# A change to a kernel

A Trainium2 kernel in Tile. Each change is traced through the code before it is run; then its result is given, and at the end why.

## The reference

~~~python
import math
import jax, jax.numpy as jnp
from jax import lax
import numpy as np
D_MODEL = 1024
BATCH = 1
SEQ = 512
DEPTH = 2
FOX_HEADS = 8
FOX_HEAD_DIM = 64
DIFF_HEADS = 4
DIFF_HEAD_DIM = 64
DIFF_V_DIM = 2 * DIFF_HEAD_DIM
FOX_WIDTH = FOX_HEADS * FOX_HEAD_DIM
DIFF_WIDTH = DIFF_HEADS * DIFF_V_DIM
MIX_WIDTH = FOX_WIDTH + DIFF_WIDTH
D_FF = 2816
Q_BLOCK = 128
ROPE_THETA = 10000.0
NORM_EPS = 1e-5
FFN_RES_WEIGHT = 0.5
IN_SPLITS = [FOX_WIDTH, FOX_WIDTH, FOX_WIDTH, FOX_HEADS,
             2 * DIFF_HEADS * DIFF_HEAD_DIM, 2 * DIFF_HEADS * DIFF_HEAD_DIM, DIFF_WIDTH]
IN_COLS = int(sum(IN_SPLITS))
IN_OFFSETS = [int(v) for v in np.cumsum(IN_SPLITS)[:-1]]
kernel_name = "hymba_fox_diffattn_macaron"
def _rmsnorm(x, gain):
    x32 = x.astype(jnp.float32)
    y = x32 * lax.rsqrt(jnp.mean(x32 * x32, axis=-1, keepdims=True) + NORM_EPS)
    return (y * gain.astype(jnp.float32)).astype(x.dtype)
def _swiglu(h, w_gate_up, w_down):
    g, u = jnp.split(h @ w_gate_up, 2, axis=-1)
    return (jax.nn.silu(g) * u) @ w_down
def _rope_tables(seq, dim):
    inv_freq = 1.0 / (ROPE_THETA ** (jnp.arange(0, dim, 2, dtype=jnp.float32) / dim))
    pos = jnp.arange(seq, dtype=jnp.float32)
    freqs = pos[:, None] * inv_freq[None, :]
    emb = jnp.concatenate([freqs, freqs], axis=-1)
    return jnp.cos(emb), jnp.sin(emb)
def _apply_rope(t, cos, sin):
    t32 = t.astype(jnp.float32)
    t1, t2 = jnp.split(t32, 2, axis=-1)
    rot = jnp.concatenate([-t2, t1], axis=-1)
    return (t32 * cos + rot * sin).astype(t.dtype)
def _causal_block_attention(q_f, k_f, v_f, cum_f, q_d, k_d, v_d, lam):
    B, Hf, S, Df = q_f.shape
    Hd, Dh = q_d.shape[1], q_d.shape[-1]
    Dv = v_d.shape[-1]
    nb = S // Q_BLOCK
    qf_blk = jnp.moveaxis(q_f.reshape(B, Hf, nb, Q_BLOCK, Df), 2, 0)
    cf_blk = jnp.moveaxis(cum_f.reshape(B, Hf, nb, Q_BLOCK), 2, 0)
    qd_blk = jnp.moveaxis(q_d.reshape(B, Hd, 2, nb, Q_BLOCK, Dh), 3, 0)
    k_pos = jnp.arange(S)
    scale_f = Df ** -0.5
    scale_d = Dh ** -0.5
    def one_block(args):
        qf, cf, qd, blk = args
        q_pos = blk * Q_BLOCK + jnp.arange(Q_BLOCK)
        causal = k_pos[None, :] <= q_pos[:, None]
        s_f = jnp.einsum('bhqd,bhkd->bhqk', qf, k_f).astype(jnp.float32) * scale_f
        s_f = s_f + cf[..., :, None] - cum_f[..., None, :]
        s_f = jnp.where(causal, s_f, -jnp.inf)
        p_f = jax.nn.softmax(s_f, axis=-1)
        o_f = jnp.einsum('bhqk,bhkd->bhqd', p_f.astype(v_f.dtype), v_f)
        s_d = jnp.einsum('bhcqd,bhckd->bhcqk', qd, k_d).astype(jnp.float32) * scale_d
        s_d = jnp.where(causal, s_d, -jnp.inf)
        p_d = jax.nn.softmax(s_d, axis=-1)
        a_d = p_d[:, :, 0] - lam * p_d[:, :, 1]
        o_d = jnp.einsum('bhqk,bhkd->bhqd', a_d.astype(v_d.dtype), v_d)
        return o_f, o_d
    o_f, o_d = lax.map(one_block, (qf_blk, cf_blk, qd_blk, jnp.arange(nb)))
    o_f = jnp.moveaxis(o_f, 0, 2).reshape(B, Hf, S, Df)
    o_d = jnp.moveaxis(o_d, 0, 2).reshape(B, Hd, S, Dv)
    return o_f, o_d
def _hybrid_mixer(h, w_in, forget_bias, lq1, lk1, lq2, lk2, subln, w_out, lambda_init):
    B, S, _ = h.shape
    proj = h @ w_in
    fq, fk, fv, ff, dq, dk, dv = jnp.split(proj, IN_OFFSETS, axis=-1)
    to_heads_f = lambda t: t.reshape(B, S, FOX_HEADS, FOX_HEAD_DIM).transpose(0, 2, 1, 3)
    q_f, k_f, v_f = to_heads_f(fq), to_heads_f(fk), to_heads_f(fv)
    log_f = jax.nn.log_sigmoid((ff + forget_bias).astype(jnp.float32))
    cum_f = jnp.cumsum(log_f.transpose(0, 2, 1), axis=-1)
    to_heads_d = lambda t: t.reshape(B, S, DIFF_HEADS, 2, DIFF_HEAD_DIM).transpose(0, 2, 3, 1, 4)
    cos, sin = _rope_tables(S, DIFF_HEAD_DIM)
    q_d = _apply_rope(to_heads_d(dq), cos, sin)
    k_d = _apply_rope(to_heads_d(dk), cos, sin)
    v_d = dv.reshape(B, S, DIFF_HEADS, DIFF_V_DIM).transpose(0, 2, 1, 3)
    lam = (jnp.exp(jnp.sum(lq1.astype(jnp.float32) * lk1.astype(jnp.float32)))
           - jnp.exp(jnp.sum(lq2.astype(jnp.float32) * lk2.astype(jnp.float32)))
           + lambda_init)
    o_f, o_d = _causal_block_attention(q_f, k_f, v_f, cum_f, q_d, k_d, v_d, lam)
    o_d = _rmsnorm(o_d, subln) * (1.0 - lambda_init)
    o_f = o_f.transpose(0, 2, 1, 3).reshape(B, S, FOX_WIDTH)
    o_d = o_d.transpose(0, 2, 1, 3).reshape(B, S, DIFF_WIDTH)
    return jnp.concatenate([o_f, o_d], axis=-1) @ w_out
def setup_inputs(seed: int = 0) -> dict:
    key = jax.random.key(seed)
    ks = jax.random.split(key, 20)
    nrm = lambda k, shape, fan_in: jax.random.normal(k, shape, jnp.float32) * fan_in ** -0.5
    gain = lambda k, shape: 1.0 + 0.02 * jax.random.normal(k, shape, jnp.float32)
    return {
        "x": jax.random.normal(ks[0], (BATCH, SEQ, D_MODEL), jnp.float32),
        "ffn1_norm": gain(ks[1], (DEPTH, D_MODEL)),
        "ffn1_w_gate_up": nrm(ks[2], (DEPTH, D_MODEL, 2 * D_FF), D_MODEL),
        "ffn1_w_down": nrm(ks[3], (DEPTH, D_FF, D_MODEL), D_FF),
        "mix_norm": gain(ks[4], (DEPTH, D_MODEL)),
        "w_in": nrm(ks[5], (DEPTH, D_MODEL, IN_COLS), D_MODEL),
        "forget_bias": jax.random.uniform(ks[6], (DEPTH, FOX_HEADS), jnp.float32, 1.0, 4.0),
        "lambda_q1": 0.1 * jax.random.normal(ks[7], (DEPTH, DIFF_HEAD_DIM), jnp.float32),
        "lambda_k1": 0.1 * jax.random.normal(ks[8], (DEPTH, DIFF_HEAD_DIM), jnp.float32),
        "lambda_q2": 0.1 * jax.random.normal(ks[9], (DEPTH, DIFF_HEAD_DIM), jnp.float32),
        "lambda_k2": 0.1 * jax.random.normal(ks[10], (DEPTH, DIFF_HEAD_DIM), jnp.float32),
        "diff_subln": gain(ks[11], (DEPTH, DIFF_V_DIM)),
        "w_out": nrm(ks[12], (DEPTH, MIX_WIDTH, D_MODEL), MIX_WIDTH),
        "ffn2_norm": gain(ks[13], (DEPTH, D_MODEL)),
        "ffn2_w_gate_up": nrm(ks[14], (DEPTH, D_MODEL, 2 * D_FF), D_MODEL),
        "ffn2_w_down": nrm(ks[15], (DEPTH, D_FF, D_MODEL), D_FF),
        "final_norm": gain(ks[16], (D_MODEL,)),
    }
def reference(x, ffn1_norm, ffn1_w_gate_up, ffn1_w_down, mix_norm, w_in, forget_bias,
              lambda_q1, lambda_k1, lambda_q2, lambda_k2, diff_subln, w_out,
              ffn2_norm, ffn2_w_gate_up, ffn2_w_down, final_norm):
    for layer in range(DEPTH):
        lambda_init = 0.8 - 0.6 * math.exp(-0.3 * layer)
        x = x + FFN_RES_WEIGHT * _swiglu(_rmsnorm(x, ffn1_norm[layer]),
                                         ffn1_w_gate_up[layer], ffn1_w_down[layer])
        x = x + _hybrid_mixer(_rmsnorm(x, mix_norm[layer]), w_in[layer], forget_bias[layer],
                              lambda_q1[layer], lambda_k1[layer], lambda_q2[layer],
                              lambda_k2[layer], diff_subln[layer], w_out[layer], lambda_init)
        x = x + FFN_RES_WEIGHT * _swiglu(_rmsnorm(x, ffn2_norm[layer]),
                                         ffn2_w_gate_up[layer], ffn2_w_down[layer])
    return _rmsnorm(x, final_norm)
_drawn_inputs = setup_inputs
def setup_inputs(seed=0):
    import zlib
    import numpy as np
    out = dict(_drawn_inputs(seed))
    spreads = {}
    factors = {'ffn1_norm': 4.097,
     'lambda_q2': 4.713,
     'diff_subln': 16.326,
     'ffn2_norm': 5.817,
     'final_norm': 8.139,
     'mix_norm': 2.762}
    for name, (base, spread) in spreads.items():
        noise = np.random.default_rng([zlib.crc32(name.encode()), seed]).standard_normal(out[name].shape)
        drawn = base * np.exp(spread * noise) if base else spread * noise
        out[name] = __import__('jax').numpy.asarray(drawn.astype(out[name].dtype))
    for name, factor in factors.items():
        out[name] = (out[name] * factor).astype(out[name].dtype)
    return out
~~~

## The kernel

This version passes the check below. Parts that the changes do not touch are left out, as marked.

~~~python
import math
from contextlib import ExitStack
import concourse.bass as bass
import concourse.tile as tile
from concourse import mybir
from concourse._compat import with_exitstack
F32 = mybir.dt.float32
F32R = mybir.dt.float32r
BF16 = mybir.dt.bfloat16
AF = mybir.ActivationFunctionType
ALU = mybir.AluOpType
AX = mybir.AxisListType
P = 128
S = 512
D = 1024
KT = D // P
KP = KT // 2
FF = 2816
DEPTH = 2
FOX_H = 8
DIFF_H = 4
NB = S // P
EPS = 1e-5
WARM = 10
V_BANKS = "aaab"
LAG = 1
LEAD = 70
TARGET = [128, 228, 280, 334, 380, 466, 478, 512, 520, 552, 564, 594, 612]
PARTS_OF = [(256, 512, 512, 512, 512, 512)] + [(512, 512, 256, 512, 512, 512)] * (2 * DEPTH - 1)
BLOCKS = ("11", "12", "21", "22")
B11, B21, B22, T1, T2, T3, T4 = range(7)
XFORM = {"1": B11, "2": B21, "3": B22, "4": T4, "5": T1, "6": T2, "7": T3}
STEADY = "1562734"
FIRST = "1256374"
def rf(t):
    return t.bitcast(F32)
@with_exitstack
def trunk(ctx, tc, xT, x, gains, gain_row, w_gu, w_dn, w_in, w_ff, w_out, fbias, lams, subln, consts, rope, out):
    nc = tc.nc
    act, dve, pool, pe, sp = nc.scalar, nc.vector, nc.gpsimd, nc.tensor, nc.sync
    const = ctx.enter_context(tc.tile_pool(name="const", bufs=1))
    sb = ctx.enter_context(tc.tile_pool(name="sb", bufs=1))
    sm = ctx.enter_context(tc.tile_pool(name="sm", bufs=4))
    ps = ctx.enter_context(tc.tile_pool(name="ps", bufs=1, space=bass.MemoryType.PSUM))
    dram = ctx.enter_context(tc.tile_pool(name="dram", bufs=2, space=bass.MemoryType.DRAM))
    turn = {}
    def nxt(key, n):
        i = turn.get(key, 0)
        turn[key] = i + 1
        return i % n
    def psum(tag, name=None):
        return ps.tile([P, S], F32, tag=tag, name=name or f"ps_{tag}", bufs=3 if tag == "a" else 5)
    def home(tag, shape, dt, name):
        return sb.tile(shape, dt, tag=tag, name=name, bufs=1)
    def t_tile(shape, dt, name, i=None):
        return home(f"t{nxt('t', 6) if i is None else i}", shape, dt, name)
    step = [1024]
    def split(src, hi, lo):
        act.copy(out=hi, in_=src)
        dve.tensor_tensor(out=lo, in0=src, in1=rf(hi), op=ALU.subtract)
        return hi, lo
    def split_w(src, hi, lo):
        w = min(step[0], src.shape[-1])
        for o in range(0, src.shape[-1], w):
            split(src[:, o:o + w], hi[:, o:o + w], lo[:, o:o + w])
        return hi, lo
    def ring_tile(tag, cols):
        g = home(tag, [P, 2, 1024], F32R, "wg")
        return g[:, 0, :cols], g[:, 1, :cols]
    def raw_tile(tag, cols, src):
        t = home(tag, [P, 1024], F32, "raw")
        w = min(step[0], cols)
        for o in range(0, cols, w):
            sp.dma_start(out=t[:, o:o + w], in_=src[:, o:o + w])
        return t[:, :cols]
    RING = ("G4", "G3", "G2", "G0", "G1")
    MIX = ("G1", "G2", "G0")
    stream = []
    busy = set()
    def forms(order, groups, cols, where, ring0):
# ... lines 81 to 85 left out
        last = {"11": ("2", "6"), "12": ("3",), "22": ("4",), "5": ("5", "6"), "7": ("7",)}
        def get(b, h, must=True):
            if (b, h) in raw:
                return raw[b, h]
# ... lines 90 to 123 left out
    def gu_units(n, c, order, i):
        groups = PARTS_OF[n][c] // 256
        base = sum(8 if w == 512 else 4 for w in PARTS_OF[n][:c])
        tags = {("11", 0): "R0", ("11", 1): "R1", ("7", 0): "R2", ("22", 0): "V0", ("7", 1): "V1",
                ("22", 1): "V2", ("12", 0): "V3", ("12", 1): "V4", ("5", 0): "s0", ("5", 1): "s1"}
        if groups == 1:
            tags = {(b, 0): tags[b, 1] for b in ("11", "7", "22", "12", "5")}
        return forms(order, groups, 1024, lambda b, h: (
            tags.get((b, h)), w_gu[n, base + BLOCKS.index(b) * groups + h] if b in BLOCKS else None), i)
    def dn_units(n, c, order, i):
        cols = PARTS_OF[n][c] // 256 * 512
        base = sum(PARTS_OF[n][:c]) // 256 * 4 * 512
        tags = {"11": "s2", "7": "R2", "22": "V0", "12": "V3", "5": "s0"}
        def where(b, h):
            src = None
            if b in BLOCKS:
                o = base + BLOCKS.index(b) * cols
                src = w_dn[n, o * P:(o + cols) * P].rearrange("(p s) -> p s", p=P)
            return tags.get(b), src
        return forms(order, 1, cols, where, i)
    def plain(src, raw_tag, tag):
        got = []
        def need():
            if not got and raw_tag not in busy:
                busy.add(raw_tag)
                got.append(raw_tile(raw_tag, 1024, src))
        def make():
            need()
            busy.discard(raw_tag)
            if tag is None:
                w = xt_[len_x.pop(0)]
                return split(got[0], w[:, 0:1024], w[:, 1024:2048])
            return split(got[0], *ring_tile(tag, 1024))
        return tag, 3, need, make
    NCH = len(PARTS_OF[0])
    PARTS = [("u", 0)]
# ... lines 160 to 162 left out
    def part_order(kind, c):
        return FIRST if (kind, c) == ("u", 0) else STEADY
    xt_ = [None] * KP
    len_x = list(range(KP)) * DEPTH
    OUT_K = (4, 5, 6, 7, 0, 1, 2)
# ... lines 168 to 182 left out
    def ensure(n):
        while len(ready) < n and pos[0] < len(stream):
            tag, _, _, make = stream[pos[0]]
            if tag in live:
                return
            pos[0] += 1
            if tag is not None:
                live.add(tag)
            ready.append((tag, make()))
            for i, (_, early, need, _) in enumerate(stream[pos[0]:pos[0] + 9]):
                if i < early and running:
                    need()
    def next_w(ahead=4, keep=False):
        live.discard(now[0])
        ensure(1 + ahead)
        tag, w = ready.pop(0)
        now[0] = None if keep else tag
        return w
    gains_sb = const.tile([P, 7, KT], F32, name="gains_sb")
    ngains = const.tile([P, 7, KT], F32, name="ngains")
    warm_in = const.tile([P, 5], BF16, name="warm_in")
    pool.memset(warm_in, 0.0)
    zero = const.tile([P, 1], F32, name="zero")
# ... lines 206 to 211 left out
    ident = const.tile([P, P], F32, name="ident")
    identb = const.tile([P, P], BF16, name="identb")
    maskw = const.tile([P, S], BF16, name="maskw")
    maskb = maskw[:, S - P:S]
    ones = const.tile([P, P], F32R, name="ones")
    eps_t = const.tile([P, 1], F32, name="eps_t")
    subln_sb = const.tile([P, DEPTH], F32, name="subln_sb")
    fb_sb = const.tile([P, DEPTH, NB, FOX_H], F32, name="fb_sb")
    pt3 = [const.tile([P, 256], F32R, name=f"pt3_{j}") for j in range(2)]
    xs = [const.tile([P, D], F32, name=f"x{t}") for t in range(NB)]
# ... lines 222 to 234 left out
    def refine(y, v, t):
        dve.tensor_tensor(out=t, in0=v, in1=y, op=ALU.mult)
        dve.tensor_tensor(out=t, in0=t, in1=y, op=ALU.mult)
        dve.tensor_scalar(out=t, in0=t, scalar1=-0.5, scalar2=1.5, op0=ALU.mult, op1=ALU.add)
        dve.tensor_tensor(out=y, in0=y, in1=t, op=ALU.mult)
    norm = {}
    def squares(half):
        if "ss" not in norm:
            norm["ss"] = sm.tile([P, NB], F32, tag="ss", name="ss", bufs=2)
        for t in (2 * half, 2 * half + 1):
            sq = home("s2", [P, 1024], F32, "sq")
            act.activation(out=sq, in_=xs[t], func=AF.Square, accum_out=norm["ss"][:, t:t + 1])
    def half_squares(ts, c):
        if "s2" not in norm:
            norm["s2"] = sm.tile([P, 2, NB], F32, tag="ss", name="ss2", bufs=2)
        for t in ts:
            sq = home("s2", [P, S], F32, "sq")
            act.activation(out=sq, in_=xs[t][:, c * S:(c + 1) * S], func=AF.Square,
                           accum_out=norm["s2"][:, c, t:t + 1])
    def rms(ss=None):
        st = sm.tile([P, 4, NB], F32, tag="nst", name="nst", bufs=2)
# ... lines 256 to 265 left out
        norm["rc"], norm["nr"] = rc, nr
    def turn_x(half, kp, tag=None):
        p = psum(tag or "ab"[nxt("turn", 2)], "ps_t")
        for e in range(2):
            for j in range(2):
                k = 2 * kp + e
                pe.transpose(p[:, e * 256 + j * P:e * 256 + (j + 1) * P],
                             xs[2 * half + j][:, k * P:(k + 1) * P], ident)
        return p.rearrange("p (e s) -> p e s", e=2)
    opened = set()
    def prep_plain(n, half, kp, src=None):
        src = turn_x(half, kp) if src is None else src
        if kp not in opened:
            opened.add(kp)
            xt_[kp] = home(f"XA{kp}", [P, 4 * S], F32R, f"XA{kp}")
        for e in range(2):
            g = gains_sb[:, n, 2 * kp + e:2 * kp + e + 1]
            o = e * S + half * 256
            hi, lo = xt_[kp][:, o:o + 256], xt_[kp][:, 2 * S + o:2 * S + o + 256]
            act.activation(out=hi, in_=src[:, e], func=AF.Copy, scale=g)
            dve.scalar_tensor_tensor(out=lo, in0=src[:, e], scalar=g, in1=rf(hi), op0=ALU.mult, op1=ALU.subtract)
    bt = {}
    def form_tiles(i, name):
        return home(f"XA{i}", [P, 2, 4, 256], F32R, name), home(f"XB{i}", [P, 2, 3, 256], F32R, name)
    def form(xf, f, ts):
        t, i = (xf[0], f) if f < 4 else (xf[1], f - 4)
        return t[:, 0, i, ts], t[:, 1, i, ts]
    def form_split(t, ws, i0, i1):
        split(ws, t[:, 0, i0:i1], t[:, 1, i0:i1])
    def prep_forms(n, half, kp, src=None):
        src = turn_x(half, kp) if src is None else src
        g = [gains_sb[:, n, 2 * kp + e:2 * kp + e + 1] for e in range(2)]
        ng = ngains[:, n, 2 * kp:2 * kp + 1]
        if half == 0:
            b = bt[kp] = t_tile([P, 2, 256], F32, "bt", kp)
            for e in range(2):
                act.activation(out=b[:, e], in_=src[:, e], func=AF.Copy, scale=g[e])
            xt_[kp] = form_tiles(kp, f"xf{kp}")
            form_split(xt_[kp][0], b, 0, 2)
            return
        b = bt.pop(kp)
        w = home(f"w{kp % 2}", [P, 5, 256], F32, "ws")
        act.activation(out=w[:, 0], in_=src[:, 1], func=AF.Copy, scale=g[1])
        dve.scalar_tensor_tensor(out=w[:, 1], in0=src[:, 0], scalar=ng, in1=b[:, 0], op0=ALU.mult, op1=ALU.add)
        dve.scalar_tensor_tensor(out=w[:, 3], in0=src[:, 0], scalar=ng, in1=w[:, 0], op0=ALU.mult, op1=ALU.add)
        rest(w, b[:, 1])
        form_split(xt_[kp][0], w[:, 0:2], 2, 4)
        form_split(xt_[kp][1], w[:, 2:5], 0, 3)
    def rest(w, b21):
        dve.scalar_tensor_tensor(out=w[:, 2], in0=w[:, 1], scalar=-1.0, in1=w[:, 0], op0=ALU.mult, op1=ALU.subtract)
        dve.scalar_tensor_tensor(out=w[:, 4], in0=w[:, 2], scalar=-1.0, in1=b21, op0=ALU.mult, op1=ALU.subtract)
    def mm3(p, lhs, rhs, start, stop, again=False):
        (lh, ll), (rh, rl) = lhs, rhs
        pe.matmul(p, lh, rh, start=start, stop=False, skip_group_check=again)
        pe.matmul(p, lh, rl, start=False, stop=False, skip_group_check=again)
        pe.matmul(p, ll, rh, start=False, stop=stop, skip_group_check=again)
# ... lines 322 to 335 left out
    def banks(tag, name):
        return [psum(tag, name) for p in range(2)]
# ... lines 338 to 345 left out
        def keep(nm, p, src):
            t = tl[nm][p] = t_tile([P, S], F32, nm, spots[nm][p])
            act.copy(out=t[:, 0:cols], in_=src[:, 0:cols])
# ... lines 349 to 352 left out
            def w(nm):
                return tl[nm][p][:, cs]
# ... lines 355 to 393 left out
        for kp in range(cols // 256):
# ... lines 395 to 422 left out
    def down(order, after, yf, x_done):
        pa, own = banks("b", "ps_c"), {}
        kps = len(yf)
        def upd(t, half, src, scale):
            xc = xs[t][:, half * S:(half + 1) * S]
            dve.scalar_tensor_tensor(out=xc, in0=src, scalar=scale, in1=xc, op0=ALU.mult, op1=ALU.add)
# ... lines 429 to 444 left out
        for i, q in enumerate(order):
# ... lines 446 to 451 left out
            product(q, 0, kps, S, yf, pp, done)
            for f in after.pop(i, ()):
                f()
            x_done(q)
    def ffn(n, pieces, x_done, first=None):
        hs, yf = {}, {}
        def turned(c):
            yf[c] = []
            fs = turn_h(PARTS_OF[n][c], hs.pop(c), (("X", 2), ("X", 3)) if c == NCH - 1 else ("y0", "y1"), yf[c])
            return {1 + i: [f] for i, f in enumerate(fs)}
        for kind, c in PARTS:
            if (kind, c) == ("u", 0) and first:
                hs[c] = first()
            elif kind == "u":
                after = pieces if c == 0 else turned(c - 1)
                if c == 1 and first:
                    after = {2: after.pop(1), **pieces}
                hs[c] = gate_up(PARTS_OF[n][c], c, part_order(kind, c), after)
            else:
                after = turned(NCH - 1) if c == NCH - 2 else {}
                down(STEADY, after, yf.pop(c), x_done if c == NCH - 1 else lambda q: None)
    side = {}
    LENT = ("s0", "s1", "s2", "V0", "V1", "V2", "V3", "V4")
    def mixer_loads(l):
        rt = home("V4", [P, 2, S], F32, "rope")
        lt = t_tile([P, 7, 64], F32, "lt")
        tri_f = home("V1", [P, S], F32, "tri_f")
        side.update(rope=rt, lt=lt, tri_f=tri_f)
        with tc.issue_after(norm["mark"].ins):
            act.dma_start(out=rt, in_=rope)
            act.dma_start(out=lt[:, 0:4], in_=lams[l:l + 1].partition_broadcast(P))
            act.dma_start(out=lt[:, 6], in_=w_ff[l])
            act.dma_start(out=tri_f, in_=consts[:, 2 * P:2 * P + S])
    def mixer(l, n_next, mid):
        lam_init = 0.8 - 0.6 * math.exp(-0.3 * l)
        busy.update(LENT)
        xg = []
        for k in range(KT):
            xk, o = xt_[k // 2], (k % 2) * S
            xg.append((xk[:, o:o + S], xk[:, 2 * S + o:3 * S + o]))
        rope_t = [side["rope"][:, i] for i in range(2)]
        lt, tri_f = side["lt"], side["tri_f"]
        wf = lt[:, 6].rearrange("p (k h) -> p k h", h=FOX_H)
        tri = home("V2", [P, S], F32R, "tri")
        pg = [home(f"G{3 + i}", [P, 2048], F32, f"pg{i}") for i in range(2)]
        PR = {3: 0, 2: 512, 1: 896, 0: 1152}
        def pr_tile(u, qb):
            w = (qb + 1) * P
            return pg[u % 2][:, PR[qb]:PR[qb] + w]
        def pm_tile():
            return pg[nxt("pm", 2)][:, 1280:1792]
        def pair():
            t = home(f"s{nxt('pair', 3)}", [P, 2, S], F32R, "pair")
            return t[:, 0], t[:, 1]
        ys = [home(f"y{i}", [P, 8, S], F32R, f"y{i}") for i in range(2)]
        bb = [home(f"b{i}", [P, S], F32, f"bb{i}") for i in range(2)]
        def y_pair(i):
            return ys[i // 4][:, i % 4], ys[i // 4][:, 4 + i % 4]
# ... lines 510 to 512 left out
        ls = sm.tile([P, 2], F32, tag="ls", name="ls", bufs=1)
        dve.tensor_reduce(out=ls, in_=lp, axis=AX.X, op=ALU.add)
        nlam = sm.tile([P, 1], F32, tag="nlam", name="nlam", bufs=1)
        sub_s = sm.tile([P, 1], F32, tag="sub_s", name="sub_s", bufs=1)
        dve.tensor_scalar(out=sub_s, in0=subln_sb[:, l:l + 1], scalar1=1.0 - lam_init, scalar2=None, op0=ALU.mult)
        HH = 2 * FOX_H
        wfs = sm.tile([P, KT, HH], F32R, tag="wfs", name="wfs", bufs=1)
# ... lines 520 to 523 left out
        def finish_norm():
            p = psum("b")
            pe.matmul(p, rf(ones), nrm.pop("dg"), start=True, stop=True)
            rb = nrm["rb"] = bb[0]
            act.copy(out=rb, in_=p)
            for i in range(2):
                dve.tensor_tensor(out=rope_t[i], in0=rope_t[i], in1=rb, op=ALU.mult)
            exl = sm.tile([P, 2], F32, tag="exl", name="exl", bufs=1)
            with tc.issue_after(norm["root"].ins):
                act.activation(out=exl, in_=ls, func=AF.Exp)
            dve.tensor_scalar(out=nlam, in0=exl[:, 1:2], scalar1=exl[:, 0:1], scalar2=-lam_init,
                              op0=ALU.subtract, op1=ALU.add)
        def diag():
            dg = t_tile([P, S], F32, "dg")
            for b in range(NB):
                db, r = dg[:, b * P:(b + 1) * P], norm["rc"][:, b:b + 1]
                if b < 2:
                    dve.tensor_scalar(out=db, in0=ident, scalar1=r, scalar2=None, op0=ALU.mult)
                else:
                    act.mul(out=db, in_=ident, mul=r)
            return dg
        def v_mm():
            pv = [psum(c) for c in V_BANKS]
            for b in range(4):
                wh, wl = next_w(2)
                for kk in range(2):
                    k = 2 * b + kk
                    sl = slice(kk * S, (kk + 1) * S)
                    xh, xl = xg[k]
                    for t in range(NB):
# ... lines 554 to 560 left out
        def diff_v():
            rc = norm["rc"]
            yield from v_mm()
            pv = nrm.pop("pv")
            for t in range(NB):
                vh, vl = y_pair(t)
                act.activation(out=vh, in_=pv[t], func=AF.Copy, scale=rc[:, t:t + 1])
                dve.scalar_tensor_tensor(out=vl, in0=pv[t], scalar=rc[:, t:t + 1], in1=rf(vh),
                                         op0=ALU.mult, op1=ALU.subtract)
                vd.append((vh, vl))
# ... lines 571 to 583 left out
        cum_d = dram.tile([FOX_H, S], F32, name="cum_d")
        def gates():
# ... lines 586 to 594 left out
            NZ = NB * FOX_H
# ... lines 596 to 620 left out
            for t in range(NB):
                for j in range(2):
                    pe.matmul(pc[0:FOX_H, t * P:S], sh[:, j, t, :], tri[:, 0:S - t * P],
                              start=t == 0 and j == 0, stop=t == NB - 1 and j == 1)
            cs = t_tile([P, S], F32, "cs")
            act.copy(out=cs[0:FOX_H], in_=pc[0:FOX_H])
# ... lines 627 to 629 left out
        SCALE = -0.125
        def split_q(t):
            qkt = [home(f"XB{nxt('qk', KP)}", [P, 3, S], F32R, "qk") for _ in range(2)]
            q1 = [t[:, 2] for t in qkt]
            for m in range(2):
                own = slice(64 * m, 64 * m + 64)
                oth = slice(64 - 64 * m, P - 64 * m)
                act.mul(out=q1[m][own], in_=t[own], mul=SCALE)
                dve.scalar_tensor_tensor(out=q1[m][oth], in0=t[own], scalar=SCALE, in1=rf(q1[m][own]),
                                         op0=ALU.mult, op1=ALU.subtract)
            return q1, qkt
        def split_k(t, qkt):
            kk = []
            for m in range(2):
                k_ = qkt[m][:, 0:2]
                dup = t_tile([P, S], F32, "kdup")
                for half in range(2):
                    sp.dma_start(out=dup[64 * half:64 * half + 64], in_=t[64 * m:64 * m + 64])
                act.copy(out=k_[:, 0], in_=dup)
                dve.tensor_tensor(out=k_[:, 1], in0=dup, in1=rf(k_[:, 0]), op=ALU.subtract)
                kk.append(k_)
            return kk
        def evict(name, c, p, res):
# ... lines 653 to 656 left out
                dve.tensor_tensor(out=b_, in0=p, in1=rope_t[1], op=ALU.mult)
                dve.tensor_tensor(out=t, in0=p, in1=rope_t[0], op=ALU.mult)
                for q in range(4):
                    o = (q ^ 1) * 32
                    sp.dma_start(out=c_[q * 32:(q + 1) * 32], in_=b_[o:o + 32])
                dve.tensor_tensor(out=t, in0=t, in1=c_, op=ALU.add)
            else:
                dve.tensor_tensor(out=t, in0=p, in1=nrm["rb"], op=ALU.mult)
            if c == 0:
                res.extend(split_q(t))
            else:
                res[1] = split_k(t, res[1])
        wait = []
        def first_proj(name, turn, prep):
            res = []
            ensure(3)
            tag = ready[0][0]
            ws, ps_ = [next_w(2, keep=True), next_w(1)], [psum("a") for _ in range(2)]
            def mms(c, ks):
                for k in ks:
                    sl = slice(k * P, (k + 1) * P)
                    mm3(ps_[c], (ws[c][0][:, sl], ws[c][1][:, sl]), xg[k], k == 0, k == KT - 1)
            mms(0, range(4))
            mms(1, range(2))
            turn()
            mms(1, range(2, 4))
            prep()
            mms(0, range(4, KT))
            live.discard(tag)
            nrm["dg"] = diag()
            mms(1, range(4, KT))
            wait.extend((name, c, ps_[c], res) for c in range(2))
            qk[name] = res
        def proj(name):
            res = []
            for c in range(2):
                wh, wl = next_w(2 if name != ("f", 3) else 1 - c)
                p = psum("a")
                for k in range(KT):
                    sl = slice(k * P, (k + 1) * P)
                    mm3(p, (wh[:, sl], wl[:, sl]), xg[k], k == 0, k == KT - 1)
                    if wait and k == 1:
                        finish_norm()
                        while wait:
                            evict(*wait.pop(0))
                    yield 3
                evict(name, c, p, res)
            qk[name] = res
        units = [("d", h) for h in range(DIFF_H)] + [("f", h) for h in range(FOX_H)]
        probs = [[] for _ in units]
        def scores(q1, kk, m, qb, masked):
            n = (qb + 1) * P
            w = max(n, 256)
            p = psum("b")
            lq = q1[m][:, qb * P:n]
            pe.matmul(p[:, 0:w], lq, kk[m][:, 0, 0:w], start=True, stop=False)
            pe.matmul(p[:, 0:w], lq, kk[m][:, 1, 0:w], start=False, stop=not masked)
            if masked:
                pe.matmul(p[:, qb * P:n], identb, maskb, start=False, stop=True)
            return p
        cbs = {}
        def softmax_step(u, qb):
            kind, h = units[u]
            n = (qb + 1) * P
            st = sm.tile([P, 6], F32, tag="st", name="st", bufs=6)
            if kind == "d":
                q1, kk = qk[("d", h)]
                pm = []
                for m in range(2):
                    p = scores(q1, kk, m, qb, False)
                    e = pr_tile(u, qb) if m == 0 else pm_tile()
                    dve.tensor_tensor_reduce(out=e[:, 0:n], in0=p[:, 0:n], in1=maskw[:, S - n:S], op0=ALU.add,
# ... lines 729 to 738 left out
            else:
                q1, kk = qk[("f", h // 2)]
                if qb == 0:
                    cbs[h] = rope_t[h % 2]
                    sp.dma_start(out=cbs[h], in_=cum_d[h:h + 1, :].partition_broadcast(P))
                p = scores(q1, kk, h % 2, qb, True)
                e = pr_tile(u, qb)
                dve.tensor_tensor_reduce(out=e, in0=p[:, 0:n], in1=cbs[h][:, 0:n], op0=ALU.add, op1=ALU.min,
# ... lines 747 to 773 left out
        def split_o(i, u):
            oh, ol = y_pair(i)
            act.copy(out=oh, in_=u)
            dve.tensor_tensor(out=ol, in0=u, in1=rf(oh), op=ALU.subtract)
            ovt[i] = (oh, ol)
# ... lines 779 to 806 left out
                def stats():
                    pq = psum("b")
                    pe.matmul(pq[0:32], ones[:, 0:32], sh_, start=True, stop=False)
                    pe.matmul(pq[0:32], ones[:, 0:32], sl_, start=False, stop=True)
                    act.activation(out=vv[32 * h:32 * h + 32], in_=pq[0:32], func=AF.Identity, scale=1.0 / P,
                                   bias=eps_t[0:32])
                    if h == DIFF_H - 1:
                        diff_norm()
# ... lines 815 to 826 left out
        def diff_norm():
            v_d = dram.tile([DIFF_H, S], F32, name="v_d")
            ms_d = dram.tile([DIFF_H, S], F32, name="ms_d")
# ... lines 830 to 838 left out
            def one(h):
                rbd = t_tile([P, S], F32, "rbd")
                sp.dma_start(out=rbd, in_=ms_d[h:h + 1, :].partition_broadcast(P))
                u = t_tile([P, S], F32, "ou")
                dve.scalar_tensor_tensor(out=u, in0=ov[h], scalar=sub_s, in1=rbd, op0=ALU.mult, op1=ALU.mult)
                split_o(4 + h, u)
# ... lines 845 to 847 left out
        GROUPS = [(t, c) for t in range(2) for c in range(2)]
        def take_wo(k):
            if k not in wo:
                wo[k] = next_w(0, keep=True)
            return wo[k]
        def out_mm(p, g, half, k, first, last):
            (t, c), (wh, wl) = g, wo[k]
            ts = slice((2 * half + t) * P, (2 * half + t + 1) * P)
            oh, ol = ovt[k]
            sl = slice(c * S, (c + 1) * S)
            mm3(p, (oh[:, ts], ol[:, ts]), (wh[:, sl], wl[:, sl]), first, last)
        def out_add(p, g, half):
            t, c = g
            xc = xs[2 * half + t][:, c * S:(c + 1) * S]
            dve.tensor_tensor(out=xc, in0=p, in1=xc, op=ALU.add)
        po1 = {}
        def out_early():
            for i, k in enumerate(early):
                take_wo(k)
                for g in GROUPS[:3]:
                    if i == 0:
                        po1[g] = psum("a")
                    out_mm(po1[g], g, 0, k, i == 0, False)
                    yield 3
            g = GROUPS[3]
            po1[g] = psum("b")
            for i, k in enumerate(early):
                out_mm(po1[g], g, 0, k, i == 0, False)
                yield 3
            take_wo(2)
            for g in GROUPS:
                out_mm(po1[g], g, 0, 2, False, False)
                yield 3
        def out_rest():
# ... lines 882 to 887 left out
            for g in GROUPS:
                out_mm(po1[g], g, 0, 3, False, True)
                out_add(po1[g], g, 0)
            GR2 = [(t, c) for c in range(2) for t in range(2)]
            po2 = {g: psum("a" if i < 3 else "b") for i, g in enumerate(GR2)}
            for k in (4, 5, 6, 7):
                for g in GR2:
                    out_mm(po2[g], g, 1, k, k == 4, False)
            for kp in range(KP):
                prep_forms(n_next, 0, kp)
            squares(0)
            for k in (3, 1):
                for g in GR2:
                    out_mm(po2[g], g, 1, k, False, False)
            for g in GR2:
                for k in (0, 2):
                    out_mm(po2[g], g, 1, k, False, k == 2)
                out_add(po2[g], g, 1)
            live.difference_update(MIX)
        def run(g):
            for _ in g:
                pass
        early = [4, 5, 6, 7, 0, 1]
        def filler():
            yield from proj(("d", 1))
            yield from diff_v()
            yield from proj(("d", 2))
            gt = gates()
            for w in gt:
                if w == 0:
                    break
                yield w
            for p_, n in ((proj(("d", 3)), 3), (proj(("f", 0)), 3)):
                for _ in range(n):
                    yield next(p_)
                next(gt)
                yield from p_
            yield from fox_v()
            for j in range(1, 4):
                yield from proj(("f", j))
            yield from out_early()
        first_proj(("d", 0), *mid)
        fill = filler()
        done = [0]
        def fill_to(n):
            while done[0] < n:
                w = next(fill, None)
                if w is None:
                    return
                done[0] += w
        fill_to(LEAD)
        target = [LEAD] + TARGET
        for s in range(4 * len(units) + 5 + LAG):
            u, i = divmod(s, 4)
            def pace(j):
                a = target[min(u, len(target) - 1)]
                b = target[min(u + 1, len(target) - 1)]
                fill_to(a + (b - a) * (3 * i + j) / 12)
            now, later[:] = list(later[:1]), later[1:]
            v, kb = divmod(s - 4 - LAG, 4)
# ... lines 948 to 959 left out
        while later:
            later.pop(0)()
        run(fill)
        out_rest()
    last_ = {}
    def tail(q):
        gr, st = last_.get("gr"), last_.get("st")
        def cols(c):
            return slice(c * S, (c + 1) * S)
        def sq(t, c):
            j = t_tile([P, S], F32, "sq")
            act.activation(out=j, in_=xs[t][:, cols(c)], func=AF.Square, accum_out=st[:, c, t:t + 1])
        def finish(t0, early):
            ts = slice(t0, t0 + 2)
            w, r, v = st[:, 2, ts], st[:, 3, ts], st[:, 4, ts]
            dve.tensor_tensor(out=w, in0=st[:, 0, ts], in1=st[:, 1, ts], op=ALU.add)
            act.activation(out=r, in_=w, func=AF.Sqrt, scale=1.0 / D, bias=last_["eps"])
            dve.tensor_scalar(out=v, in0=w, scalar1=1.0 / D, scalar2=EPS, op0=ALU.mult, op1=ALU.add)
            dve.reciprocal(out=r, in_=r)
            dve.tensor_tensor(out=w, in0=v, in1=r, op=ALU.mult)
            dve.tensor_tensor(out=w, in0=w, in1=r, op=ALU.mult)
            dve.tensor_scalar(out=w, in0=w, scalar1=-0.5, scalar2=1.5, op0=ALU.mult, op1=ALU.add)
            dve.tensor_tensor(out=r, in0=r, in1=w, op=ALU.mult)
            for t in (t0, t0 + 1):
                for c in (1, 0):
                    xc = xs[t][:, cols(c)]
                    if c == early:
                        act.activation(out=xc, in_=xc, func=AF.Copy, scale=r[:, t - t0:t - t0 + 1])
                    else:
                        dve.scalar_tensor_tensor(out=xc, in0=xc, scalar=r[:, t - t0:t - t0 + 1], in1=gr[:, cols(c)],
                                                 op0=ALU.mult, op1=ALU.mult)
                    sp.dma_start(out=out[t * P:(t + 1) * P, cols(c)], in_=xc)
        def early_half(t, c):
            sq(t, c)
            pool.tensor_tensor(out=xs[t][:, cols(c)], in0=xs[t][:, cols(c)], in1=gr[:, cols(c)], op=ALU.mult)
        if q == "1":
            gr = last_["gr"] = home("XA0", [P, D], F32, "gr")
            sp.dma_start(out=gr, in_=gain_row.partition_broadcast(P))
            last_["st"] = sm.tile([P, 5, NB], F32, tag="fst", name="fst", bufs=1)
            with tc.issue_after(norm["mark"].ins):
                act.activation(out=zero, in_=zero, func=AF.Sqrt)
            eps_z = last_["eps"] = sm.tile([P, 1], F32, tag="nlam", name="eps_z", bufs=1)
            dve.tensor_scalar(out=eps_z, in0=zero, scalar1=EPS, scalar2=None, op0=ALU.add)
        elif q == "7":
            for t in (0, 1):
                early_half(t, 0)
        elif q == "3":
            for t in (2, 3):
                early_half(t, 1)
            for t in (2, 3):
                sq(t, 0)
            finish(2, 1)
        elif q == "4":
            for t in (0, 1):
                sq(t, 1)
            finish(0, 0)
    held = []
    def to_next(prep, first, q):
        if q == "1":
            opened.clear()
            first()
        elif q == "2":
            half_squares((0, 1), 0)
        elif q == "7":
            for kp in (0, 1):
                prep(0, kp, None)
            half_squares((2, 3), 1)
        elif q == "3":
            held[:] = [turn_x(1, 2, "a"), turn_x(1, 3, "b")]
        elif q == "4":
            for kp in (0, 1):
                prep(1, kp, turn_x(1, kp, "b"))
            half_squares((2, 3), 0)
    def rest_turn(tag):
        held.extend(turn_x(0, kp, tag) for kp in (2, 3))
    def rest_prep(prep):
        for kp in (2, 3):
            prep(0, kp, held.pop(0))
    def rest_of(prep):
        s1 = [turn_x(0, kp, "a") for kp in (2, 3)]
        for kp in (2, 3):
            prep(0, kp, s1[kp - 2])
    def second_rest(prep):
        for kp in (2, 3):
            prep(1, kp, held.pop(0))
    def sums():
        half_squares((0, 1), 1)
        rms()
    xf = home("y0", [P, KP, 2, S], F32, "xin")
    def load_xt(half, kp):
        hs = slice(half * 256, half * 256 + 256)
        sp.dma_start(out=xf[:, kp, :, hs], in_=xT[:, kp, :, hs])
    pool.tensor_scalar(out=ngains, in0=gains_sb, scalar1=-1.0, scalar2=None, op0=ALU.mult)
    FIRST_W = ("R2", "V0", "V1", "V2")
    busy.update(FIRST_W)
    w0 = []
# ... lines 1056 to 1059 left out
    for kp in range(1, KP):
        load_xt(0, kp)
        w0.append(raw_tile(FIRST_W[kp], 1024, w_gu[0, kp]))
    for kp in range(KP):
        load_xt(1, kp)
    running.append(True)
    def first_part():
        g3 = home("y1", [P, KP, 3, 256], F32, "g3")
        w5 = [home(t, [P, 5, 256], F32, "ws") for t in ("w0", "w1", "G0", "G1")]
        pg = [psum("ab"[t // 2], "ps_g") for t in range(NB)]
        acc = t_tile([P, S], F32, "acc", 4)
        def gained(kp, e, half):
            if half == 0:
                return g3[:, kp, e]
            return g3[:, kp, 2] if e == 0 else w5[kp][:, 0]
        def part(half, kp):
            for e in range(2):
                act.activation(out=gained(kp, e, half), in_=xf[:, kp, e, half * 256:half * 256 + 256], func=AF.Copy,
                               scale=gains_sb[:, 0, 2 * kp + e:2 * kp + e + 1])
        def mms(half, kp):
            for e in range(2):
                for j in range(2):
                    pe.matmul(pg[2 * half + j], gained(kp, e, half)[:, j * P:(j + 1) * P],
                              w0[kp][:, e * S:(e + 1) * S], start=kp + e == 0, stop=kp == KP - 1 and e == 1)
        def square(half, kp):
            ts = slice(half * 256, half * 256 + 256)
            for e in range(2):
                k = 2 * kp + e
                sq = acc[:, ts] if k == 0 else t_tile([P, 256], F32, "sq", 2 + k % 2)
                act.activation(out=sq, in_=xf[:, kp, e, ts], func=AF.Square)
                if k:
                    dve.tensor_tensor(out=acc[:, ts], in0=acc[:, ts], in1=sq, op=ALU.add)
        def half_forms(kp):
            xt_[kp] = form_tiles(kp, f"xf{kp}")
            form_split(xt_[kp][0], g3[:, kp, 0:2], 0, 2)
        def other_forms(kp):
            w, b12 = w5[kp], g3[:, kp, 2]
            dve.tensor_tensor(out=w[:, 1], in0=g3[:, kp, 0], in1=b12, op=ALU.subtract)
            dve.tensor_tensor(out=w[:, 3], in0=w[:, 0], in1=b12, op=ALU.subtract)
            rest(w, g3[:, kp, 1])
            form_split(xt_[kp][0], w[:, 0:2], 2, 4)
            form_split(xt_[kp][1], w[:, 2:5], 0, 3)
        for kp in range(KP):
            part(0, kp)
            mms(0, kp)
        for kp in range(KP):
            half_forms(kp)
            square(0, kp)
        for kp in range(KP):
# ... lines 1109 to 1111 left out
        for kp in range(KP):
            square(1, kp)
        ensure(2)
        mms(1, 0)
        mms(1, 1)
        p = psum("a")
        for b in range(NB):
            pe.matmul(p[:, b:b + 1], acc[:, b * P:(b + 1) * P], rf(ones[:, 0:1]), start=True, stop=True)
        for kp in (2, 3):
            mms(1, kp)
        busy.difference_update(FIRST_W)
        for kp in (0, 1):
# ... lines 1124 to 1130 left out
            h = hs[t // 2][t % 2]
            act.activation(out=h, in_=pg[t][:, 0:256], func=AF.Silu, scale=rc[:, t:t + 1])
        for t in range(NB):
            h = hs[t // 2][t % 2]
            dve.scalar_tensor_tensor(out=h, in0=pg[t][:, 256:512], scalar=rc[:, t:t + 1], in1=h,
                                     op0=ALU.mult, op1=ALU.mult)
        for kp in (2, 3):
            other_forms(kp)
        return hs
    def load_x():
        for t in range(NB):
            sp.dma_start(out=xs[t], in_=x[t * P:(t + 1) * P, :])
    pieces = {4: [load_x]}
    for l in range(DEPTH):
        n = 3 * l + 1
        plain_ = lambda half, kp, src, n=n: prep_plain(n, half, kp, src)
        forms_ = lambda half, kp, src, n=n: prep_forms(n + 1, half, kp, src)
        nforms_ = lambda half, kp, src, n=n: prep_forms(n + 2, half, kp, src)
        ffn(2 * l, pieces, lambda q, l=l: to_next(plain_, lambda: mixer_loads(l), q), None if l else first_part)
        second_rest(plain_)
        def prep():
            rest_prep(plain_)
            sums()
        mixer(l, n + 1, (lambda: rest_turn("b"), prep))
        pieces = {0: [lambda: [forms_(1, kp, None) for kp in (0, 1)]],
                  1: [lambda: [forms_(1, kp, None) for kp in (2, 3)], lambda: squares(1), rms]}
        if l < DEPTH - 1:
            ffn(2 * l + 1, pieces, lambda q: to_next(nforms_, lambda: None, q))
            pieces = {0: [lambda f=nforms_: rest_of(f)], 1: [lambda f=nforms_: second_rest(f), sums]}
        else:
            ffn(2 * l + 1, pieces, tail)
def _consts(np):
    c = np.zeros((P, P + 640), np.float32)
    i = np.arange(P)
    c[i, i] = 1.0
    c[:, P:2 * P] = np.where(i[None, :] <= i[:, None], 0.0, 1e30)
    c[:, 2 * P:2 * P + S] = (np.arange(S)[None, :] >= i[:, None]).astype(np.float32)
    inv = (1.0 / (np.float32(10000.0) ** (np.arange(0, 64, 2, dtype=np.float32) / np.float32(64)))).astype(np.float32)
    fr = (np.arange(S, dtype=np.float32)[:, None] * inv[None, :]).astype(np.float32)
    cos, sin = np.cos(fr).T.astype(np.float32), np.sin(fr).T.astype(np.float32)
    r = np.stack([np.concatenate([cos] * 4), np.concatenate([sin, -sin] * 2)], 1)
    return c, np.ascontiguousarray(r, np.float32)
def kernel(**inp):
# ... lines 1174 to 1178 left out
    def by_k(w):
        *b, K, N = w.shape
        w = w.reshape(*b, K // P, P, N // P, P)
        nb = len(b)
        return w.transpose(*range(nb), nb + 2, nb + 1, nb, nb + 3)
# ... lines 1184 to 1186 left out
    g = [a[n][l] for l in range(DEPTH) for n in ("ffn1_norm", "mix_norm", "ffn2_norm")] + [a["final_norm"]]
    arrays["gains"] = con(np.stack(g).reshape(7, KT, P).transpose(2, 0, 1))
    def blocks(w, cols):
        w = w.reshape(-1, 2, P, 2, cols)
        return [w[:, e, :, c] for c in range(2) for e in range(2)]
    gu, dn = [], []
    for l in range(DEPTH):
        for j in (1, 2):
            chunks = PARTS_OF[2 * l + j - 1]
            col0 = [sum(chunks[:i]) for i in range(len(chunks))]
            wg, wd = a[f"ffn{j}_w_gate_up"][l], a[f"ffn{j}_w_down"][l]
            parts = []
            for c0, w in zip(col0, chunks):
                both = np.stack([wg[:, c0:c0 + w], wg[:, FF + c0:FF + c0 + w]], 1)
                if l + j == 1 and c0 == 0:
                    parts.append(both.reshape(KP, 2, P, S).transpose(0, 2, 1, 3).reshape(KP, P, 1024))
                    continue
# ... lines 1204 to 1218 left out
    def v_blocks(w):
        return w.reshape(DEPTH, 4, 2, P, 512).transpose(0, 1, 3, 2, 4).reshape(DEPTH, 4, P, 1024)
    def qk_blocks(q, k):
        b = np.stack([by_k(q), by_k(k)], 2)
        return b.reshape(DEPTH, 8, P, 1024)
# ... lines 1224 to 1228 left out
    arrays["fbias"] = con(np.tile(a["forget_bias"][:, None, :], (1, NB, 1)))
# ... lines 1230 to 1233 left out
    aps = [nc.dram_tensor(n, v.shape, mybir.dt.from_np(v.dtype), kind="ExternalInput").ap()
           for n, v in arrays.items()]
    aps.append(nc.dram_tensor("out", (S, D), F32, kind="ExternalOutput").ap())
# ... lines 1237 to 1242 left out
~~~

## The check

Each version is built for the chip and then run in the instruction-level simulator with its race detector on. The run must end, and the outputs must be finite and agree with the reference within bounds. A version can fail by a data race, a semaphore race, a deadlock, NaN or inf, wrong values, a read of memory that it has not written, or a refusal by the build. The simulator fills memory that was never written with NaN and refuses most reads of bytes that still belong to an earlier tile. Tile gives a tile its slot at its first write; tiles of one tag take their slots in the order in which the code first writes them, while other ready work may be reordered; a deadlock over slots is found when the kernel is built.

## Change 1, to the kernel above

~~~diff
--- before.py
+++ after.py
@@ -482,7 +482,7 @@
             act.dma_start(out=lt[:, 0:4], in_=lams[l:l + 1].partition_broadcast(P))
             act.dma_start(out=lt[:, 6], in_=w_ff[l])
             act.dma_start(out=tri_f, in_=consts[:, 2 * P:2 * P + S])
-    def mixer(l, n_next, mid):
+    def mixer(l, n_next, prep):
         lam_init = 0.8 - 0.6 * math.exp(-0.3 * l)
         busy.update(LENT)
         xg = []
@@ -672,19 +672,27 @@
             ensure(3)
             tag = ready[0][0]
             ws, ps_ = [next_w(2, keep=True), next_w(1)], [psum("a") for _ in range(2)]
-            def mms(c, ks):
+            def mms(c, ks, ts):
                 for k in ks:
                     sl = slice(k * P, (k + 1) * P)
-                    mm3(ps_[c], (ws[c][0][:, sl], ws[c][1][:, sl]), xg[k], k == 0, k == KT - 1)
-            mms(0, range(4))
-            mms(1, range(2))
-            turn()
-            mms(1, range(2, 4))
-            prep()
-            mms(0, range(4, KT))
+                    mm3(ps_[c][:, ts], (ws[c][0][:, sl], ws[c][1][:, sl]), [x_[:, ts] for x_ in xg[k]],
+                        k == 0, k == KT - 1, True)
+            h0, h1 = slice(0, 256), slice(256, S)
+            mms(0, range(4), h0)
+            s1 = [turn(1, kp) for kp in (0, 1)]
+            mms(1, range(4), h0)
+            for kp in (0, 1):
+                prep(1, kp, s1[kp])
+            s0 = [turn(0, kp) for kp in (2, 3)]
+            mms(0, range(4), h1)
+            for kp in (2, 3):
+                prep(0, kp, s0[kp - 2])
+            mms(1, range(4), h1)
+            sums()
+            mms(0, range(4, KT), slice(0, S))
             live.discard(tag)
             nrm["dg"] = diag()
-            mms(1, range(4, KT))
+            mms(1, range(4, KT), slice(0, S))
             wait.extend((name, c, ps_[c], res) for c in range(2))
             qk[name] = res
         def proj(name):
@@ -926,7 +934,7 @@
             for j in range(1, 4):
                 yield from proj(("f", j))
             yield from out_early()
-        first_proj(("d", 0), *mid)
+        first_proj(("d", 0), lambda half, kp: turn_x(half, kp, "b"), prep)
         fill = filler()
         done = [0]
         def fill_to(n):
@@ -1014,7 +1022,7 @@
                 sq(t, 1)
             finish(0, 0)
     held = []
-    def to_next(prep, first, q):
+    def to_next(prep, first, q, late=False):
         if q == "1":
             opened.clear()
             first()
@@ -1027,14 +1035,9 @@
         elif q == "3":
             held[:] = [turn_x(1, 2, "a"), turn_x(1, 3, "b")]
         elif q == "4":
-            for kp in (0, 1):
+            for kp in () if late else (0, 1):
                 prep(1, kp, turn_x(1, kp, "b"))
             half_squares((2, 3), 0)
-    def rest_turn(tag):
-        held.extend(turn_x(0, kp, tag) for kp in (2, 3))
-    def rest_prep(prep):
-        for kp in (2, 3):
-            prep(0, kp, held.pop(0))
     def rest_of(prep):
         s1 = [turn_x(0, kp, "a") for kp in (2, 3)]
         for kp in (2, 3):
@@ -1146,12 +1149,9 @@
         plain_ = lambda half, kp, src, n=n: prep_plain(n, half, kp, src)
         forms_ = lambda half, kp, src, n=n: prep_forms(n + 1, half, kp, src)
         nforms_ = lambda half, kp, src, n=n: prep_forms(n + 2, half, kp, src)
-        ffn(2 * l, pieces, lambda q, l=l: to_next(plain_, lambda: mixer_loads(l), q), None if l else first_part)
+        ffn(2 * l, pieces, lambda q, l=l: to_next(plain_, lambda: mixer_loads(l), q, True), None if l else first_part)
         second_rest(plain_)
-        def prep():
-            rest_prep(plain_)
-            sums()
-        mixer(l, n + 1, (lambda: rest_turn("b"), prep))
+        mixer(l, n + 1, plain_)
         pieces = {0: [lambda: [forms_(1, kp, None) for kp in (0, 1)]],
                   1: [lambda: [forms_(1, kp, None) for kp in (2, 3)], lambda: squares(1), rms]}
         if l < DEPTH - 1:
~~~

### Trace

1. The diff, hunk by hunk.
 - `mixer(l, n_next, prep)`: the third parameter changes from a pair of functions to one function.
 - `first_proj`: `mms` gains a column slice `ts`, and `mm3` gets `ps_[c][:, ts]`, column-sliced `xg[k]` and `again=True`. Two PSUM tiles of tag "a" are touched. The order becomes half-column groups for k 0..3, then full width for k 4..7. Transposes and preps for halves 1 and 0 and the call `sums()` are put in between, with PSUM tag "b".
 - The call site passes `lambda half, kp: turn_x(half, kp, "b")` and `prep`.
 - `to_next` gains `late`. With it, q "4" no longer transposes and preps `(1, 0)` and `(1, 1)`.
 - `rest_turn` and `rest_prep` are removed.
 - The layer loop passes `True` for `late` and `plain_` as `prep`.

2. Names and signatures. `prep` in `mixer` is `plain_`, of the form `(half, kp, src)`, and the calls `prep(1, kp, s1[kp])` and `prep(0, kp, s0[kp - 2])` match it. `sums` is defined in `trunk` after `mixer`, but before the layer loop calls `mixer`, so the closure finds it. The parameter `turn` hides the dictionary only inside `first_proj`; `turn_x` still reaches `nxt`, and with a tag given it does not need `nxt`. `for kp in () if late else (0, 1)` iterates over the conditional expression. No remaining printed line names the removed helpers. `xg[k]` sliced into a two-element list unpacks in `(rh, rl) = rhs`. This closes.

3. Who writes `xg` before each read? `xg` is k = 2·kp + e, 512 columns, where half 0 is columns 0..255.
 - `mms(0, range(4), h0)` reads kp 0 and 1, half 0, which `to_next` at q "7" writes by `prep(0, kp, None)`.
 - `mms(0, range(4), h1)` reads kp 0 and 1, half 1. These bytes now come from `prep(1, kp, s1[kp])`, which stands before it in the code.
 - k 4..7 read kp 2 and 3. Half 1 comes from `second_rest(plain_)` before `mixer`, half 0 from `prep(0, kp, s0[kp - 2])` before the full-width calls.
 - `xt_[kp]` exists for all four when `mixer` builds `xg`: kp 0 and 1 are opened at q "7", kp 2 and 3 in `second_rest`.
 Every read has its writer earlier, and Tile carries the dependency.

4. Do PSUM slots suffice? Tag "a" has 3 buffers. `held[0]` took one and is consumed in `second_rest`; `ps_` takes two. Tag "b" has 5. The four transposes `s1` and `s0` use four, and each is released after its prep. No later "b" tile is needed to release these. No cycle shows.

5. Norm state. `sums()` calls `half_squares((0, 1), 1)` and `rms()`; the other sums were made at q "2", "7" and "4". It precedes `nrm["dg"] = diag()`, which reads `norm["rc"]`. Part of `rms` is left out, but its call keeps its place before `diag`, so nothing moves across its reader.

6. Shapes of the half-width matmuls. `lh` is [128,128], the moving operand [128,256] F32R, and the output 256 fp32 columns: 1024 bytes, inside one 2 KiB bank. The operands are legal in size and memory. `again=True` reaches `skip_group_check`, so the check of groups is asked not to object to these groups.

7. Accumulation flags in one bank. The line is `mm3(ps_[c][:, ts], ..., k == 0, k == KT - 1, True)`, and `mm3` gives `start=start` to the first of its three matmuls. For c = 0, the trips that touch bank `ps_[0]`, in PE program order:
 - h0, k=0: start on columns 0..255. The bits of the bank are cleared, then set for 0..255. k=1..3 add. Columns 0..255 hold the sum over k 0..3, with bits set.
 - h1, k=0: start on columns 256..511 of the same tile. k=1..3 add.
 - full width, k=4: start is False on columns 0..511; k=5..7 add, with stop at k=7.
 Suspicion: does the h1 start disturb the bits of columns 0..255?

8. The Trainium skill's PSUM page states that on trn2 a first matmul clears the written-bits, not the data, over the whole 2 KiB bank containing its output, on the quadrants it writes, whichever bytes it writes. The output has 128 partitions, so all four quadrants are cleared. `psum` gives `[P, S]` F32, which is 2048 bytes a partition, so both halves lie in exactly one bank. After h1's k=0 matmul the bits of columns 0..255 are clear while their data remains. h1's following matmuls set bits only for columns 256..511.

9. Next comes `mms(0, range(4, KT), slice(0, S))`. Its first matmul, k=4 with `lh`, `rh`, has start False. On columns 256..511 the bits are set, so it adds. On columns 0..255 the bits are clear, so it overwrites and sets the bits. The sum over k 0..3 is lost there. The remaining two matmuls of k=4, and those of k 5..7, add onto the overwritten value. Columns 0..255 end as the sum over k 4..7 alone, and columns 256..511 as the full sum over k 0..7.

10. Does any line re-set the bits between? Between h1 and the full-width call for c=0 stand `prep` (ScalarE and VectorE work on other tiles), `mms(1, range(4), h1)` in the other bank, and `sums()`. None is a matmul into columns 0..255 of `ps_[0]`. Engine writes would not set bits anyway. MATMULs complete in program order on TensorE, so no reordering rescues it; all these matmuls write one tile and stay ordered. For c=1 the order is h0, h1, full, so the loss is the same.

11. Contrast with other printed multi-range uses of a bank. In `gates`, `start=t == 0 and j == 0` occurs once and covers columns 0..511, later ones being narrower without start. `p[:, b:b + 1]` in `first_part` has one-matmul groups that never accumulate afterwards. Those keep their values under the bank-wide clear; the new code accumulates onto a half whose bits were cleared.

12. Where the values go. `wait.extend((name, c, ps_[c], res) ...)` sends both banks to `evict`, partly left out, whose printed lines multiply `p` by `rope_t`. So q and k of diff head 0 for tokens 0..255 come from half the contraction, in both layers. The data are finite: the overwritten value is an ordinary product. Scores of that head for queries 0..255, and for all later queries against keys 0..255, are wrong. `diff_norm` and `out_mm` carry the head into the residual, and `diff_subln` is scaled by 16.326, so the error is far above rounding.

13. Weighing. Names, operand writers, slots and norm order close. The build has no printed reason to refuse, and the group check is skipped. No memory is read unwritten, and no wait is changed by hand. The bit clear by the second start is certain on every schedule and raises no error; it shows only against the reference. The forecast is wrong, finite values.

Verdict before the run: it gives wrong values (chance of passing: 4 in 100).

### Result

The version gave wrong values.

~~~text
output 0 (1, 512, 1024): relative error 7.927e-01 (under 2e-2 is asked for); farthest at (0, 12, 727): -27.436243057250977 for 7.760134696960449
~~~

## Trying a fix

Steps 8 and 9 found this fault; 7.927e-01 and -27.436243057250977 for 7.760134696960449 are its finite, wrong values carried to the output. Each bank needs one start, on its h0 group. Other printed multi-range banks, listed in step 11, are free of the slip.

~~~diff
--- before.py
+++ after.py
@@ -677,5 +677,5 @@
                     sl = slice(k * P, (k + 1) * P)
                     mm3(ps_[c][:, ts], (ws[c][0][:, sl], ws[c][1][:, sl]), [x_[:, ts] for x_ in xg[k]],
-                        k == 0, k == KT - 1, True)
+                        k == 0 and ts.start == 0, k == KT - 1, True)
             h0, h1 = slice(0, 256), slice(256, S)
             mms(0, range(4), h0)
~~~

The h0 start clears the whole bank's bits, so h1's first matmul, without start, overwrites columns 256..511 and sets them; columns 0..255 keep theirs, and k 4..7 add everywhere. The risk is a checker that objects to h1 opening without a start, or a second value fault hidden under the first. `again` skips the group check, and operands, slots and norm order already closed, so passing is likely. Chance of passing: 92 in 100.

The patched version passed the check.

The patch cures the fault: `k == 0 and ts.start == 0` leaves one start per bank, and the run's values agree. It adds no order and gives up no part of the change; the order of the half-width groups stays. The cause counts 7.927e-01 among the "wrong values": it is the relative error. Step 11 does not list every printed bank that is written in several column ranges: `turn_x` and `scores` do it too. They are free of the slip as well, since the transposes of `turn_x` never accumulate and `scores` starts once, over every column to which it later adds. The patched version was not run on a chip.

## Why change 1 failed

The rule is the Trainium skill's, on its PSUM page: a matmul with start clears the written-bits of the whole 2 KiB bank on the quadrants it writes, and a later matmul without start overwrites where the bit is clear. Before the change `k == 0` came once per bank, at full width, so no second start could clear a partial sum. A chip would be harmed too: the page measured this clearing on trn2, with no error raised.

The trace in hindsight. The forecast was right. Steps 7 to 9 decided it.

Step 11 is false in part: it says `start=t == 0 and j == 0` in `gates` has "later ones being narrower without start", but t=0, j=1 is also full width, `tri[:, 0:S]`. The single start, on which the contrast rests, holds.

The result settles the doubts of steps 2 to 6: the patched version keeps those names, slots, half-width shapes and `sums()` and passes. Steps 5 and 12 leaned on `rms` and `evict`, partly left out; the finding does not need them.

To carry over. When an accumulation is split into column ranges of one PSUM bank and later continued across them, check that only the first matmul issued in that bank and quadrant carries the start flag, especially where `skip_group_check` is set.
